# Encoder layer with three gated mixers, convolutional feed-forward and final normalisation

A Trainium2 kernel in Tile, and a series of changes to it. Each change is traced through the code, then its result is given.

The kernel runs one encoder layer over 272 tokens, with the weights of all projections but the eight gate columns in `wif` arriving as 128 × 128 blocks in one fixed order. `Stream` loads slabs of eight blocks by DMA, splits each on ScalarE and VectorE into a high part and a remainder, and `proj` adds three matmuls per block into a PSUM bank. `proj` puts its evacuation in `deferred`; each new slab calls `tick()`, which issues everything in `deferred` and then one step of a generator from `background`, alternating between the two foremost. Attention and the `ml_gen` heads run as such generators between the projections. Tile supplies the semaphores and gives each tile a slot of its tag, so tiles that share a tag such as `y0`, `y1`, `m0` or `acc` follow one another as the earlier one is released.

## The inputs

The reference program's inputs, by name, type and shape:

~~~text
x: float32 [1, 256, 2048]
meta: float32 [16, 2048]
norm_mix: float32 [1, 2048]
w_in: float32 [1, 2048, 13320]
conv_a: float32 [1, 3, 512]
b_if: float32 [1, 2, 4]
ml_norm: float32 [1, 1024]
da_lambda: float32 [1, 4, 64]
da_norm: float32 [1, 128]
w_br_a: float32 [1, 512, 2048]
w_br_m: float32 [1, 1024, 2048]
w_br_d: float32 [1, 512, 2048]
w_out: float32 [1, 2048, 2048]
norm_ffn: float32 [1, 2048]
w_up: float32 [1, 2048, 11264]
conv_ffn: float32 [1, 3, 5632]
conv_ffn_b: float32 [1, 5632]
w_down: float32 [1, 5632, 2048]
norm_f: float32 [2048]
~~~

## The kernel

This version passes the check below.

~~~python
from collections import deque
from contextlib import ExitStack
import numpy as np
import concourse.bass as bass
import concourse.tile as tile
from concourse import mybir
from concourse._compat import with_exitstack
F32 = mybir.dt.float32
F32R = mybir.dt.float32r
AF = mybir.ActivationFunctionType
ALU = mybir.AluOpType
PSUM = bass.MemoryType.PSUM
P = 128
DM = 2048
KT = DM // P
NMETA = 16
SEQ = 256
TOK = NMETA + SEQ
SKIP = NMETA - 2
TQ = TOK - SKIP
NH = 4
FF = 5632
FT = FF // P
FG = 2
FGT = FT // FG
EPS = 1e-6
NEG = -1.0e30
LAM_INIT = 0.2
BLK = 8
KTILES = [(0, 16), (16, 128), (144, 128)]
QTILES = [(14, 2, 16), (16, 128, 144), (144, 128, 272)]
ORIGIN = [15, 79, 207]
C_AX, C_AB, C_AC, C_Q, C_K, C_V, C_O = 0, 4, 8, 12, 20, 28, 36
COL_IF = 5632
COL_D = COL_IF + 2 * NH
def _const_layout():
    off, o = {}, 0
    for name, n in (
        ("mlm0", 17), ("mlm1", 145), ("mlm2", 273),
        ("dam0", 16), ("dam1", 144), ("dam2", 272),
        ("nt0_0", 17), ("nt1_0", 145), ("nt1_1", 145),
        ("nt2_0", 273), ("nt2_1", 273), ("nt2_2", 273),
        ("sel", NH * 128),
    ):
        off[name] = (o, n)
        o += n
    return off, o
COFF, CW = _const_layout()
def _constants():
    c = np.zeros((P, CW), np.float32)
    def put(name, a):
        o, n = COFF[name]
        c[: a.shape[0], o : o + n] = a
    for i, (q0, nq, nk) in enumerate(QTILES):
        t = q0 + np.arange(nq)[:, None]
        s = np.arange(nk)[None, :]
        put(f"mlm{i}", np.concatenate([np.zeros((nq, 1)), np.where(s <= t, 0.0, NEG)], 1).astype(np.float32))
        cid = lambda a: np.where(a < NMETA, 0, 1 + (a - NMETA) // 64)
        put(f"dam{i}", np.where(cid(s) <= cid(t), 0.0, NEG).astype(np.float32))
        for k, (k0, n) in enumerate(KTILES):
            if k0 >= nk:
                continue
            tt = k0 + np.arange(n)[:, None]
            ss = np.arange(-1, nk)[None, :]
            a = (tt <= ORIGIN[i]).astype(np.float32) - (tt <= ss).astype(np.float32)
            put(f"nt{i}_{k}", a)
    sel = np.zeros((NH, NH, 128), np.float32)
    for h in range(NH):
        sel[h, h] = 1.0
    put("sel", sel.reshape(NH, -1))
    return c
VEC = {}
VW = 0
for _n, _w in (("g_mix", KT), ("g_ffn", KT), ("g_f", KT), ("conv_a", 12), ("ml_norm", 8), ("da_norm", 1),
               ("conv_f", 3 * FT), ("conv_fb", FT), ("b_if", 8), ("lam", 256)):
    VEC[_n] = (VW, _w)
    VW += _w
def _jobs():
    jobs = []
    base_d = [("w_in", COL_D + i * 128) for i in range(12)]
    w = lambda i: ("w_in", i * 128)
    ga = lambda b, ct: ("w_in", COL_D + 1536 + b * DM + ct * 128)
    for h in range(NH):
        for part in range(3):
            jobs.append((base_d[part * 4 + h], 0, KT))
    for i in range(4):
        for c in (C_AX, C_AC, C_AB):
            jobs.append((w(c + i), 0, KT))
    for ct in range(KT):
        jobs.append((ga(0, ct), 0, KT))
        jobs.append((("w_br_a", ct * 128), 0, 4))
    for h in range(NH):
        for c in (C_Q, C_K, C_V, C_O):
            for j in range(2):
                jobs.append((w(c + 2 * h + j), 0, KT))
    for ct in range(KT):
        jobs.append((ga(2, ct), 0, KT))
        jobs.append((("w_br_d", ct * 128), 0, 4))
    for ct in range(KT):
        jobs.append((ga(1, ct), 0, KT))
        jobs.append((("w_br_m", ct * 128), 0, 8))
    for ct in range(KT):
        jobs.append((("w_out", ct * 128), 0, KT))
    for g in range(FG):
        for f in range(g * FGT, (g + 1) * FGT):
            jobs.append((("w_up", f * 128), 0, KT))
            jobs.append((("w_up", FF + f * 128), 0, KT))
        for ct in range(KT):
            jobs.append((("w_down", ct * 128), g * FGT, FGT))
    return jobs
NBLOCK = sum(j[2] for j in _jobs())
NSLAB = -(-NBLOCK // BLK)
class Stream:
    def __init__(self, nc, pools, src, tick, ahead, nraw):
        self.nc, self.src, self.tick = nc, src, tick
        self.praw, self.psplit = pools
        self.ahead, self.nraw = ahead, nraw
        self.raw, self.part = {}, {}
        self.nload = self.nsplit = self.n = 0
    def load_to(self, i):
        while self.nload < min(i, NSLAB):
            t = self.praw.tile([P, BLK * P], F32, tag="raw", name="w_raw")
            self.nc.sync.dma_start(t, self.src[self.nload])
            self.raw[self.nload] = t
            self.nload += 1
    def split_to(self, i):
        while self.nsplit < min(i, NSLAB):
            s = self.nsplit
            self.load_to(s + 1)
            raw = self.raw.pop(s)
            hi = self.psplit.tile([P, BLK * P], F32R, tag="hi", name="w_hi")
            lo = self.psplit.tile([P, BLK * P], F32R, tag="lo", name="w_lo")
            self.nc.scalar.copy(hi, raw)
            self.nc.vector.tensor_tensor(lo, raw, hi.bitcast(F32), op=ALU.subtract)
            self.part[s] = (hi, lo)
            self.nsplit += 1
            self.load_to(s + 1 + self.nraw)
    def block(self):
        s, j = divmod(self.n, BLK)
        self.n += 1
        if j == 0:
            self.split_to(s + 1 + self.ahead)
            self.part.pop(s - 1, None)
            self.tick()
        hi, lo = self.part[s]
        return hi[:, j * P : (j + 1) * P], lo[:, j * P : (j + 1) * P]
@with_exitstack
def encoder_layer_kernel(ctx: ExitStack, tc, xT, wst, wif, vecs, eye, consts, outT):
    nc = tc.nc
    V, S, G, T = nc.vector, nc.scalar, nc.gpsimd, nc.tensor
    base = ctx.enter_context(tc.tile_pool(name="base", bufs=1))
    praw = ctx.enter_context(tc.tile_pool(name="praw", bufs=5))
    psplit = ctx.enter_context(tc.tile_pool(name="psplit", bufs=4))
    small = ctx.enter_context(tc.tile_pool(name="small", bufs=6))
    work = ctx.enter_context(tc.tile_pool(name="work", bufs=2))
    pmm = ctx.enter_context(tc.tile_pool(name="pmm", bufs=3, space=PSUM))
    psc = ctx.enter_context(tc.tile_pool(name="psc", bufs=3, space=PSUM))
    ptr = ctx.enter_context(tc.tile_pool(name="ptr", bufs=2, space=PSUM))
    def bank(pool, tag):
        return pool.tile([P, 512], F32, tag=tag, name=tag)
    x_sb = base.tile([P, KT, TOK], F32, tag="acc", name="x_sb")
    vec = base.tile([P, VW], F32, name="vec")
    S.dma_start(vec, vecs)
    XC = 4
    for c in range(KT // XC):
        G.dma_start(x_sb[:, c * XC : (c + 1) * XC, :], xT[:, c * XC : (c + 1) * XC, :])
    ident = base.tile([P, P], F32, name="ident")
    ones = base.tile([P, P], F32, name="ones")
    S.dma_start(ident, eye)
    V.memset(ones, 1.0)
    nhalf = base.tile([P, 4], F32, name="nhalf")
    V.memset(nhalf, -0.5)
    def vs(name, i=0, n=1):
        o = VEC[name][0] + i
        return vec[:, o : o + n]
    deferred = deque()
    background = deque()
    NACT = 2
    def tick():
        while deferred:
            deferred.popleft()()
        if background:
            gens = [background[i] for i in range(min(NACT, len(background)))]
            g = gens[0]
            background.remove(g)
            try:
                next(g)
            except StopIteration:
                return
            background.insert(min(NACT - 1, len(background)), g)
    done = set()
    def mark(key, g):
        yield from g
        done.add(key)
    def drain(key=None):
        while background if key is None else key not in done:
            tick()
    stream = Stream(nc, (praw, psplit), wst, tick, ahead=3, nraw=5)
    def proj(K, xh, xl, ks, c0, c1, evac):
        ps = bank(pmm, "mm")
        o = ps[:, : c1 - c0]
        for i in range(K):
            wh, wl = stream.block()
            k = ks + i
            T.matmul(o, wh, xh[:, k, c0:c1], start=(i == 0), stop=False)
            T.matmul(o, wh, xl[:, k, c0:c1], start=False, stop=False)
            T.matmul(o, wl, xh[:, k, c0:c1], start=False, stop=(i == K - 1))
        deferred.append(lambda: evac(o))
    def split(hi, lo, src):
        S.copy(hi, src)
        V.tensor_tensor(lo, src, hi.bitcast(F32), op=ALU.subtract)
    def split_scaled(hi, lo, src, g):
        S.activation(hi, src, AF.Copy, scale=g)
        V.scalar_tensor_tensor(lo, src, g, hi.bitcast(F32), op0=ALU.mult, op1=ALU.subtract)
    def rstd_cols(acc, cols, out):
        ps = bank(ptr, "tr")
        n = len(cols)
        for j, (a, m) in enumerate(cols):
            T.matmul(ps[:m, j : j + 1], acc[:, a : a + m], ones[:, 0:1], start=True, stop=True)
        ms = small.tile([P, 4], F32, tag="ms", name="ms")
        V.memset(ms, 1.0)
        for j, (a, m) in enumerate(cols):
            V.tensor_scalar(ms[:m, j : j + 1], ps[:m, j : j + 1], 1.0 / DM, EPS, op0=ALU.mult, op1=ALU.add)
        G.tensor_tensor(out[:, :n], ms[:, :n], nhalf[:, :n], op=ALU.pow)
    def rstd_rows(cols, r, out):
        ps = bank(ptr, "tr")
        n = 0
        for j, (a, m) in enumerate(cols):
            dg = small.tile([P, P], F32, tag="dg", name="dg", bufs=2)
            V.tensor_scalar(dg[:m, :m], ident[:m, :m], r[:m, j : j + 1], None, op0=ALU.mult)
            T.matmul(ps[:, a : a + m], ones[:m, :], dg[:m, :m], start=True, stop=True)
            n = max(n, a + m)
        V.tensor_copy(out, ps[:, :n])
    uh = base.tile([P, KT, TOK], F32R, tag="uh", name="uh")
    ul = base.tile([P, KT, TOK], F32R, tag="ul", name="ul")
    mstack = ExitStack()
    mixl = ExitStack()
    ymp = mstack.enter_context(tc.tile_pool(name="ymp", bufs=1))
    sqa = ymp.tile([P, XC, TOK], F32, tag="y0", name="sqa")
    R = base.tile([P, TOK], F32, name="R")
    rcol = base.tile([P, 4], F32, name="rcol")
    stream.load_to(5)
    for k in range(KT):
        split_scaled(uh[:, k, :], ul[:, k, :], x_sb[:, k, :], vs("g_mix", k))
        if k == 3:
            stream.split_to(1)
    for c in range(KT // XC):
        xc = x_sb[:, c * XC : (c + 1) * XC, :]
        if c == 0:
            S.activation(sqa, xc, AF.Square)
        else:
            sq = ymp.tile([P, XC, TOK], F32, tag="y1", name="sq")
            S.activation(sq, xc, AF.Square)
            G.tensor_tensor(sqa, sqa, sq, op=ALU.add)
    G.tensor_tensor(sqa[:, 0:2, :], sqa[:, 0:2, :], sqa[:, 2:4, :], op=ALU.add)
    G.tensor_tensor(sqa[:, 0, :], sqa[:, 0, :], sqa[:, 1, :], op=ALU.add)
    def rows_gen():
        rstd_cols(sqa[:, 0, :], KTILES, rcol)
        rstd_rows(KTILES, rcol, R)
    deferred.append(rows_gen)
    merged = None
    mix = mixl.enter_context(tc.tile_pool(name="mix", bufs=1))
    mwork = mixl.enter_context(tc.tile_pool(name="mwork", bufs=2))
    cst = mix.tile([P, CW], F32, name="cst")
    S.dma_start(cst, consts)
    def cc(name, rows=P, a=0, n=None):
        o, w = COFF[name]
        return cst[:rows, o + a : o + (w if n is None else a + n)]
    lamp = small.tile([P, 64], F32, tag="lamp", name="lamp", bufs=2)
    lam2 = mix.tile([P, 2], F32, name="lam2")
    nlam = mix.tile([P, 1], F32, name="nlam")
    dn = mix.tile([P, 1], F32, name="dn")
    def lam_setup():
        for j in range(2):
            V.scalar_tensor_tensor(lamp, vs("lam", 128 * j, 64), 1.0, vs("lam", 128 * j + 64, 64),
                                   op0=ALU.mult, op1=ALU.mult, accum_out=lam2[:, j : j + 1])
        S.activation(lam2, lam2, AF.Exp)
        V.tensor_tensor(nlam, lam2[:, 1:2], lam2[:, 0:1], op=ALU.subtract)
        V.tensor_scalar(nlam, nlam, LAM_INIT, None, op0=ALU.subtract)
        V.tensor_scalar(dn, vs("da_norm"), 1.0 - LAM_INIT, None, op0=ALU.mult)
    dqk = ymp.tile([P, NH, TQ + TOK], F32, tag="y0", name="dqk")
    dva = ymp.tile([P, NH, 3, P], F32, tag="y1", name="dva")
    dq = [dqk[:, h, :TQ] for h in range(NH)]
    dk = [dqk[:, h, TQ:] for h in range(NH)]
    dv = [dva[:, h] for h in range(NH)]
    ydh = mix.tile([P, NH, TQ], F32R, name="ydh")
    ydl = mix.tile([P, NH, TQ], F32R, name="ydl")
    def evac_scaled(dst, c0, c1):
        return lambda ps: V.tensor_tensor(dst, ps, R[:, c0:c1], op=ALU.mult)
    def transpose_keys(src, nk, nq, tag):
        ps = bank(ptr, "tr")
        dst = mwork.tile([P, 3, P], F32, tag=tag, name=tag)
        n = 0
        for j, (k0, m) in enumerate(KTILES):
            if k0 < nk:
                T.transpose(ps[:m, j * P : j * P + nq], src[:nq, k0 : k0 + m], ident[:nq, :nq])
                n += 1
        v3 = ps[:, 0 : 3 * P].rearrange("p (j q) -> p j q", j=3)
        V.tensor_copy(dst[:16, 0, :nq], v3[:16, 0, :nq])
        if n > 1:
            S.copy(dst[:, 1:n, :nq], v3[:, 1:n, :nq])
        return dst, n
    def to_tokens(src, dst):
        ps = bank(ptr, "tr")
        for j, (k0, m) in enumerate(KTILES):
            T.transpose(ps[:m, j * P : (j + 1) * P], src[:, k0 : k0 + m], ident)
        v3 = ps[:, 0 : 3 * P].rearrange("p (j q) -> p j q", j=3)
        V.tensor_copy(dst[:16, 0, :], v3[:16, 0, :])
        S.copy(dst[:, 1:3, :], v3[:, 1:3, :])
    def v_evac(dst):
        def f(ps):
            vt = mwork.tile([P, TOK], F32, tag="vt", name="vt")
            V.tensor_tensor(vt, ps, R, op=ALU.mult)
            def g():
                to_tokens(vt, dst)
                return
                yield
            background.appendleft(g())
        return f
    def diff_gen(h, i):
        q0, nq, nk = QTILES[i]
        a = q0 - SKIP
        mx = small.tile([P, 2], F32, tag="mx", name="mx")
        rs = small.tile([P, 2], F32, tag="rs", name="rs")
        pm = []
        for m in range(2):
            ps = bank(psc, "sc")
            r = slice(64 * m, 64 * m + 64)
            T.matmul(ps[:nq, :nk], dq[h][r, a : a + nq], dk[h][r, :nk], start=True, stop=True)
            p = mwork.tile([P, TOK], F32, tag=f"p{m}", name=f"p{m}")
            V.tensor_tensor_reduce(p[:nq, :nk], ps[:nq, :nk], cc(f"dam{i}", nq), 1.0, NEG,
                                   op0=ALU.add, op1=ALU.max, accum_out=mx[:nq, m : m + 1])
            pm.append(p)
        V.tensor_scalar(mx[:nq], mx[:nq], -0.125, None, op0=ALU.mult)
        for m in range(2):
            S.activation(pm[m][:nq, :nk], pm[m][:nq, :nk], AF.Exp, bias=mx[:nq, m : m + 1], scale=0.125,
                         accum_out=rs[:nq, m : m + 1])
        V.reciprocal(rs[:nq], rs[:nq])
        V.tensor_tensor(rs[:nq, 1:2], rs[:nq, 1:2], nlam[:nq], op=ALU.mult)
        V.tensor_scalar(pm[0][:nq, :nk], pm[0][:nq, :nk], rs[:nq, 0:1], None, op0=ALU.mult)
        V.scalar_tensor_tensor(pm[0][:nq, :nk], pm[1][:nq, :nk], rs[:nq, 1:2], pm[0][:nq, :nk],
                               op0=ALU.mult, op1=ALU.add)
        yield
        aT, n = transpose_keys(pm[0], nk, nq, "aT")
        yield
        ps = bank(ptr, "tr")
        for j in range(n):
            m = KTILES[j][1]
            T.matmul(ps[:nq, :P], aT[:m, j, :nq], dv[h][:m, j, :], start=(j == 0), stop=(j == n - 1))
        o = mwork.tile([P, P], F32, tag="hs", name="o")
        os_ = mwork.tile([P, P], F32, tag="hsq", name="os")
        ss = small.tile([P, 2], F32, tag="ss", name="ss")
        S.copy(o[:nq], ps[:nq, :P])
        S.activation(os_[:nq], o[:nq], AF.Square, accum_out=ss[:nq, 0:1])
        V.tensor_scalar(ss[:nq, 1:2], ss[:nq, 0:1], 1.0 / P, EPS, op0=ALU.mult, op1=ALU.add)
        G.tensor_tensor(ss[:nq, 0:1], ss[:nq, 1:2], nhalf[:nq, 0:1], op=ALU.pow)
        V.tensor_scalar(os_[:nq], o[:nq], ss[:nq, 0:1], None, op0=ALU.mult)
        yield
        ps = bank(ptr, "tr")
        T.transpose(ps[:, :nq], os_[:nq, :], ident[:nq, :nq])
        split_scaled(ydh[:, h, a : a + nq], ydl[:, h, a : a + nq], ps[:, :nq], dn)
    def job16(c0, c1, evac):
        proj(KT, uh, ul, 0, c0, c1, evac)
    deferred.append(lam_setup)
    for h in range(NH):
        job16(SKIP, TOK, evac_scaled(dq[h], SKIP, TOK))
        job16(0, TOK, evac_scaled(dk[h], 0, TOK))
        job16(0, TOK, v_evac(dv[h]))
        for i in (2, 1, 0):
            background.append(mark(("d", h, i), diff_gen(h, i)))
    yah = mix.tile([P, 4, TQ], F32R, tag="m0", name="yah")
    yal = mix.tile([P, 4, TQ], F32R, tag="m1", name="yal")
    NA = TQ + 2
    A0 = SKIP - 2
    for i in range(4):
        ax = mwork.tile([P, NA], F32, tag="ax", name="ax")
        pa = mwork.tile([P, NA], F32, tag="pa", name="pa")
        ya = mwork.tile([P, TQ], F32, tag="ya", name="ya")
        job16(A0, TOK, evac_scaled(ax, A0, TOK))
        def ac(ps, ax=ax, pa=pa, ya=ya, i=i):
            V.tensor_tensor(pa, ps, R[:, A0:TOK], op=ALU.mult)
            V.tensor_tensor(pa, pa, ax, op=ALU.mult)
            V.tensor_scalar(ya, pa[:, 0:TQ], vs("conv_a", i), None, op0=ALU.mult)
            for j in (1, 2):
                V.scalar_tensor_tensor(ya, pa[:, j : j + TQ], vs("conv_a", 4 * j + i), ya, op0=ALU.mult, op1=ALU.add)
        def ab(ps, ax=ax, ya=ya, i=i):
            V.tensor_tensor(ax[:, :TQ], ps, R[:, SKIP:TOK], op=ALU.mult)
            V.tensor_tensor(ya, ya, ax[:, :TQ], op=ALU.mult)
            split(yah[:, i, :], yal[:, i, :], ya)
        job16(A0, TOK, ac)
        job16(SKIP, TOK, ab)
    merged = base.tile([P, KT, TQ], F32, tag="acc", name="merged")
    def gate(ct, K, bh, bl, done):
        sg = work.tile([P, TQ], F32, tag="sg", name="sg")
        def ge(ps):
            V.tensor_tensor(sg, ps, R[:, SKIP:TOK], op=ALU.mult)
            S.activation(sg, sg, AF.Sigmoid)
        job16(SKIP, TOK, ge)
        proj(K, bh, bl, 0, 0, TQ, lambda ps: done(ct, sg, ps))
    def first(ct, sg, ps):
        V.tensor_tensor(merged[:, ct, :], ps, sg, op=ALU.mult)
    def second(ct, sg, ps):
        V.tensor_tensor(sg, ps, sg, op=ALU.mult)
        V.tensor_tensor(merged[:, ct, :], merged[:, ct, :], sg, op=ALU.add)
    for ct in range(KT):
        gate(ct, 4, yah, yal, first)
    wif_raw = mix.tile([P, KT, 8], F32, name="wif_raw")
    wifh = mix.tile([P, KT, 8], F32R, name="wifh")
    wifl = mix.tile([P, KT, 8], F32R, name="wifl")
    S.dma_start(wif_raw, wif)
    lif = mix.tile([P, 3, 8], F32, name="lif")
    crow = [mix.tile([NH, 1 + q[2]], F32, name=f"crow{i}") for i, q in enumerate(QTILES)]
    nb = mix.tile([P, 3, NH], F32, name="nb")
    def gates_gen():
        split(wifh, wifl, wif_raw)
        V.memset(lif, 0.0)
        yield
        ps = bank(ptr, "tr")
        for j, (k0, m) in enumerate(KTILES):
            o = ps[:m, 8 * j : 8 * j + 8]
            for k in range(KT):
                T.matmul(o, uh[:, k, k0 : k0 + m], wifh[:, k, :], start=(k == 0), stop=False)
                T.matmul(o, ul[:, k, k0 : k0 + m], wifh[:, k, :], start=False, stop=False)
                T.matmul(o, uh[:, k, k0 : k0 + m], wifl[:, k, :], start=False, stop=(k == KT - 1))
            V.scalar_tensor_tensor(lif[:m, j, :], o, rcol[:m, j : j + 1], vs("b_if", 0, 8)[:m],
                                   op0=ALU.mult, op1=ALU.add)
        f = lif[:, :, 4:8]
        y = small.tile([P, 3, 4], F32, tag="lsy", name="lsy")
        z = small.tile([P, 3, 4], F32, tag="lsz", name="lsz")
        z2 = small.tile([P, 3, 4], F32, tag="lsz2", name="lsz2")
        V.tensor_scalar(z, f, -1.0, None, op0=ALU.mult)
        V.tensor_tensor(y, f, z, op=ALU.min)
        S.activation(y, y, AF.Exp)
        V.tensor_scalar(z, y, 2.0, None, op0=ALU.add)
        V.reciprocal(z, z)
        V.tensor_tensor(z, z, y, op=ALU.mult)
        V.tensor_tensor(z2, z, z, op=ALU.mult)
        V.tensor_scalar(y, z2, 1.0 / 17, 1.0 / 15, op0=ALU.mult, op1=ALU.add)
        for d in (13, 11, 9, 7, 5, 3, 1):
            V.tensor_tensor(y, y, z2, op=ALU.mult)
            V.tensor_scalar(y, y, 1.0 / d, None, op0=ALU.add)
        V.tensor_tensor(y, y, z, op=ALU.mult)
        V.tensor_scalar(f, f, 0.0, None, op0=ALU.min)
        V.scalar_tensor_tensor(f, y, -2.0, f, op0=ALU.mult, op1=ALU.add)
        yield
        for i, (q0, nq, nk) in enumerate(QTILES):
            ps = bank(ptr, "tr")
            kk = [j for j in range(3) if KTILES[j][0] < nk]
            for j in kk:
                m = KTILES[j][1]
                T.matmul(ps[:NH, : 1 + nk], lif[:m, j, 4:8], cc(f"nt{i}_{j}", m), start=(j == 0), stop=False)
            for j in kk:
                k0, m = KTILES[j]
                T.matmul(ps[:NH, 1 + k0 : 1 + k0 + m], lif[:m, j, 0:4], ident[:m, :m], start=False, stop=(j == kk[-1]))
            V.tensor_copy(crow[i], ps[:NH, : 1 + nk])
            ps = bank(ptr, "tr")
            for j in kk:
                m = KTILES[j][1]
                T.matmul(ps[:nq, :NH], cc(f"nt{i}_{j}", m, 1 + q0, nq), lif[:m, j, 4:8], start=(j == 0), stop=(j == kk[-1]))
            V.tensor_copy(nb[:nq, i, :], ps[:nq, :NH])
            yield
    qh, kh, vh, soh, ym = {}, {}, {}, {}, {}
    def ml_gen(h, i):
        q0, nq, nk = QTILES[i]
        a = q0 - SKIP
        st = small.tile([P, 8], F32, tag="st", name="st")
        nm, den, em, r, ss = (st[:nq, j : j + 1] for j in range(5))
        cps = bank(psc, "sc")
        T.matmul(cps[:nq, : 1 + nk], cc("sel", NH, h * P, nq), crow[i], start=True, stop=True)
        qk = bank(psc, "sc")
        for j in range(2):
            T.matmul(qk[:nq, :nk], qh[h][:, j, a : a + nq], kh[h][:, j, :nk], start=(j == 0), stop=(j == 1))
        w = mwork.tile([P, 1 + TOK], F32, tag="p0", name="w")
        V.tensor_tensor_reduce(w[:nq, : 1 + nk], cps[:nq, : 1 + nk], cc(f"mlm{i}", nq), 1.0, NEG,
                               op0=ALU.add, op1=ALU.max, accum_out=nm)
        V.tensor_scalar(nm, nm, -1.0, None, op0=ALU.mult)
        S.activation(w[:nq, 1 : 1 + nk], w[:nq, 1 : 1 + nk], AF.Exp, bias=nm)
        S.activation(em, nb[:nq, i, h : h + 1], AF.Exp, bias=nm)
        V.scalar_tensor_tensor(w[:nq, 1 : 1 + nk], qk[:nq, :nk], 1.0 / 16, w[:nq, 1 : 1 + nk],
                               op0=ALU.mult, op1=ALU.mult, accum_out=den)
        V.scalar_tensor_tensor(r, den, -1.0, den, op0=ALU.mult, op1=ALU.max)
        V.tensor_tensor(r, r, em, op=ALU.max)
        V.reciprocal(r, r)
        yield
        sT, n = transpose_keys(w[:, 1:], nk, nq, "aT")
        yield
        ps = bank(ptr, "tr")
        for j in range(n):
            m = KTILES[j][1]
            T.matmul(ps[:nq, :256], sT[:m, j, :nq], vh[h][:m, j, :], start=(j == 0), stop=(j == n - 1))
        hs = mwork.tile([P, 256], F32, tag="hs", name="hs")
        h2 = mwork.tile([P, 256], F32, tag="hsq", name="hsq")
        S.activation(hs[:nq], ps[:nq, :256], AF.Copy, scale=r)
        S.activation(h2[:nq], hs[:nq], AF.Square, accum_out=ss)
        V.tensor_scalar(em, ss, 1.0 / 256, EPS, op0=ALU.mult, op1=ALU.add)
        G.tensor_tensor(ss, em, nhalf[:nq, 0:1], op=ALU.pow)
        V.tensor_scalar(h2[:nq], hs[:nq], ss, None, op0=ALU.mult)
        yield
        ps = bank(ptr, "tr")
        for j in range(2):
            T.transpose(ps[:, j * P : j * P + nq], h2[:nq, j * P : (j + 1) * P], ident[:nq, :nq])
        y = mwork.tile([P, 2, P], F32, tag="p1", name="ymt")
        V.tensor_tensor(y[:, :, :nq], ps[:, 0:256].rearrange("p (j q) -> p j q", j=2)[:, :, :nq],
                        soh[h][:, :, a : a + nq], op=ALU.mult)
        if not ym:
            drain(("d", NH - 1, 0))
            ym["h"] = ymp.tile([P, 8, TQ], F32R, tag="y0", name="ymh")
            ym["l"] = ymp.tile([P, 8, TQ], F32R, tag="y1", name="yml")
        ymh, yml = ym["h"], ym["l"]
        split(ymh[:, 2 * h : 2 * h + 2, a : a + nq], yml[:, 2 * h : 2 * h + 2, a : a + nq], y[:, :, :nq])
    qk_sb = [(mix.tile([P, 4, TQ], F32, tag=f"m{2 * j}", name=f"qh{j}"),
              mix.tile([P, 4, TOK], F32, tag=f"m{2 * j + 1}", name=f"kh{j}")) for j in range(2)]
    background.append(gates_gen())
    for h in range(NH):
        if h > 1:
            drain(("m", h - 2, 0))
        qh[h], kh[h] = (t[:, 2 * (h % 2) : 2 * (h % 2) + 2, :] for t in qk_sb[h // 2])
        vh[h] = mix.tile([P, 3, 256], F32, tag="vh", name=f"vh{h}", bufs=2)
        soh[h] = mix.tile([P, 2, TQ], F32, tag="so", name=f"so{h}", bufs=2)
        for j in range(2):
            job16(SKIP, TOK, evac_scaled(qh[h][:, j, :], SKIP, TOK))
        for j in range(2):
            job16(0, TOK, evac_scaled(kh[h][:, j, :], 0, TOK))
        for j in range(2):
            job16(0, TOK, v_evac(vh[h][:, :, j * P : (j + 1) * P]))
        for j in range(2):
            def oe(ps, h=h, j=j):
                so = soh[h][:, j, :]
                V.tensor_tensor(so, ps, R[:, SKIP:TOK], op=ALU.mult)
                S.activation(so, so, AF.Sigmoid)
                V.tensor_scalar(so, so, vs("ml_norm", 2 * h + j), None, op0=ALU.mult)
            job16(SKIP, TOK, oe)
        for i in (2, 1, 0):
            deferred.append(lambda h=h, i=i: background.append(mark(("m", h, i), ml_gen(h, i))))
    for ct in range(KT):
        gate(ct, 4, ydh, ydl, second)
    tick()
    drain()
    mixl.close()
    mh_stack = mstack
    mhp = mh_stack.enter_context(tc.tile_pool(name="mhp", bufs=1))
    mh = mhp.tile([P, KT, TQ], F32R, name="mh")
    ml = mhp.tile([P, KT, TQ], F32R, name="ml")
    def third(ct, sg, ps):
        second(ct, sg, ps)
        split(mh[:, ct, :], ml[:, ct, :], merged[:, ct, :])
    for ct in range(KT):
        gate(ct, 8, ym["h"], ym["l"], third)
    tick()
    h2 = base.tile([P, KT, TQ], F32, tag="acc", name="h2")
    fh = base.tile([P, KT, TOK], F32R, tag="uh", name="fh")
    fl = base.tile([P, KT, TOK], F32R, tag="ul", name="fl")
    acc = base.tile([P, TQ], F32, name="acc2")
    R2 = base.tile([P, TQ], F32, name="R2")
    rc2 = base.tile([P, 4], F32, name="rc2")
    for ct in range(KT):
        xr = mhp.tile([P, TQ], F32, tag="xr", name="xr", bufs=3)
        nc.sync.dma_start(xr, xT[:, ct, SKIP:TOK])
        def oe(ps, ct=ct, xr=xr):
            h = h2[:, ct, :]
            V.tensor_tensor(h, ps, xr, op=ALU.add)
            split_scaled(fh[:, ct, :TQ], fl[:, ct, :TQ], h, vs("g_ffn", ct))
            if ct == 0:
                S.activation(acc, h, AF.Square)
            else:
                sq = mhp.tile([P, TQ], F32, tag="sq2", name="sq2", bufs=2)
                S.activation(sq, h, AF.Square)
                G.tensor_tensor(acc, acc, sq, op=ALU.add)
        proj(KT, mh, ml, 0, 0, TQ, oe)
    F_TILES = [(0, 128), (128, 128), (256, 2)]
    def r2():
        rstd_cols(acc, F_TILES, rc2)
        rstd_rows(F_TILES, rc2, R2)
    deferred.append(r2)
    while deferred:
        deferred.popleft()()
    mstack.close()
    actp = ctx.enter_context(tc.tile_pool(name="actp", bufs=1))
    fwork = ctx.enter_context(tc.tile_pool(name="fwork", bufs=2))
    A = {}
    def up_a(f, t):
        def e(ps):
            a = fwork.tile([P, TQ], F32, tag="fa", name="fa")
            V.tensor_tensor(a, ps, R2, op=ALU.mult)
            V.tensor_scalar(t, a[:, 2:TQ], vs("conv_f", 2 * FT + f), vs("conv_fb", f), op0=ALU.mult, op1=ALU.add)
            for j in (1, 0):
                V.scalar_tensor_tensor(t, a[:, j : j + SEQ], vs("conv_f", j * FT + f), t, op0=ALU.mult, op1=ALU.add)
            S.activation(t, t, AF.Gelu)
        return e
    def up_b(f, t):
        def e(ps):
            b = fwork.tile([P, SEQ], F32, tag="fb", name="fb")
            V.tensor_tensor(b, ps, R2[:, 2:TQ], op=ALU.mult)
            V.tensor_tensor(b, b, t, op=ALU.mult)
            split(A["h"][:, f % FGT, :], A["l"][:, f % FGT, :], b)
        return e
    acc3 = base.tile([P, SEQ], F32, name="acc3")
    for g in range(FG):
        for f in range(g * FGT, (g + 1) * FGT):
            t = fwork.tile([P, SEQ], F32, tag="ft", name="ft")
            proj(KT, fh, fl, 0, 0, TQ, up_a(f, t))
            if f == g * FGT:
                A["h"] = actp.tile([P, FGT, SEQ], F32R, tag="ah", name="ah")
                A["l"] = actp.tile([P, FGT, SEQ], F32R, tag="al", name="al")
            proj(KT, fh, fl, 0, 2, TQ, up_b(f, t))
        def down(ct, g=g):
            def e(ps):
                h = h2[:, ct, 2:TQ]
                V.tensor_tensor(h, ps, h, op=ALU.add)
                if g < FG - 1:
                    return
                if ct == 0:
                    S.activation(acc3, h, AF.Square)
                else:
                    sq = fwork.tile([P, TQ], F32, tag="sq2", name="sq2")
                    S.activation(sq[:, :SEQ], h, AF.Square)
                    G.tensor_tensor(acc3, acc3, sq[:, :SEQ], op=ALU.add)
                S.activation(h, h, AF.Copy, scale=vs("g_f", ct))
            return e
        for ct in range(KT):
            proj(FGT, A["h"], A["l"], 0, 0, SEQ, down(ct))
    while deferred:
        deferred.popleft()()
    rc3 = base.tile([P, 4], F32, name="rc3")
    R3 = base.tile([P, SEQ], F32, name="R3")
    O_TILES = [(0, 128), (128, 128)]
    rstd_cols(acc3, O_TILES, rc3)
    rstd_rows(O_TILES, rc3, R3)
    for c in range(KT // 4):
        eng = G if c == 3 else V
        hv = h2[:, 4 * c : 4 * c + 4, 2:TQ]
        eng.tensor_tensor(hv, hv, R3.unsqueeze(1).broadcast_to([P, 4, SEQ]), op=ALU.mult)
        (nc.sync, S)[c % 2].dma_start(outT[:, 4 * c : 4 * c + 4, :], hv)
def kernel(**inputs):
    import concourse.bacc as _bacc
    import concourse.tile as _tile
    from concourse.bass_utils import run_bass_kernel_spmd as _run
    a = {k: np.asarray(v) for k, v in inputs.items()}
    f32 = np.float32
    x = np.concatenate([a["meta"], a["x"][0]], axis=0)
    xT = np.ascontiguousarray(x.T.reshape(KT, P, TOK).transpose(1, 0, 2))
    w = {"w_in": a["w_in"][0], "w_br_a": a["w_br_a"][0], "w_br_m": a["w_br_m"][0], "w_br_d": a["w_br_d"][0],
         "w_out": a["w_out"][0], "w_up": a["w_up"][0], "w_down": a["w_down"][0]}
    wst = np.zeros((NSLAB, P, BLK * P), f32)
    b = 0
    for (name, c0), k0, K in _jobs():
        for k in range(k0, k0 + K):
            s, j = divmod(b, BLK)
            wst[s, :, j * P : (j + 1) * P] = w[name][k * P : (k + 1) * P, c0 : c0 + P]
            b += 1
    wif = np.ascontiguousarray(w["w_in"][:, COL_IF : COL_IF + 8].reshape(KT, P, 8).transpose(1, 0, 2))
    cols = lambda v: v.reshape(-1, P).T
    conv = lambda v: np.concatenate([cols(v[j]) for j in range(3)], axis=1)
    rows = lambda v: np.broadcast_to(v.reshape(1, -1), (P, v.size))
    vecs = np.ascontiguousarray(np.concatenate([
        cols(a["norm_mix"][0]), cols(a["norm_ffn"][0]), cols(a["norm_f"]),
        conv(a["conv_a"][0]), cols(a["ml_norm"][0]), cols(a["da_norm"][0]),
        conv(a["conv_ffn"][0]), cols(a["conv_ffn_b"][0]),
        rows(a["b_if"][0]), rows(a["da_lambda"][0]),
    ], axis=1))
    nc = _bacc.Bacc("TRN2", target_bir_lowering=False, num_devices=1)
    arrays, args = {}, []
    for name, v in (("xT", xT), ("wst", wst), ("wif", wif), ("vecs", vecs), ("eye", np.eye(P, dtype=f32)), ("consts", _constants())):
        arrays[f"in_{name}"] = v
        args.append(nc.dram_tensor(f"in_{name}", v.shape, mybir.dt.from_np(v.dtype), kind="ExternalInput").ap())
    args.append(nc.dram_tensor("out_0", (P, KT, SEQ), F32, kind="ExternalOutput").ap())
    with _tile.TileContext(nc) as tc:
        encoder_layer_kernel(tc, *args)
    r = _run(nc, [arrays], core_ids=[0])
    o = np.asarray(r.results[0]["out_0"])
    return np.ascontiguousarray(o.transpose(2, 1, 0).reshape(1, SEQ, DM))
~~~

## The check

Each version is built for the chip and then run in the instruction-level simulator with its race detector on. The run must end, and the outputs must be finite and agree with the reference within bounds. A version can fail by a data race (a PSUM bank conflict among them), a semaphore race, a deadlock, NaN or inf, wrong values, a read of memory that it has not written, or a refusal by the build. The simulator fills memory that was never written with NaN and refuses most reads of bytes that still belong to an earlier tile. Tile gives a tile its slot at its first write; tiles of one tag take their slots in the order in which the code first writes them, while other ready work may be reordered; a deadlock over slots is found when the kernel is built.

## Change 1, to the kernel above

~~~diff
--- before.py
+++ after.py
@@ -503,7 +503,6 @@
         V.tensor_tensor(y[:, :, :nq], ps[:, 0:256].rearrange("p (j q) -> p j q", j=2)[:, :, :nq],
                         soh[h][:, :, a : a + nq], op=ALU.mult)
         if not ym:
-            drain(("d", NH - 1, 0))
             ym["h"] = ymp.tile([P, 8, TQ], F32R, tag="y0", name="ymh")
             ym["l"] = ymp.tile([P, 8, TQ], F32R, tag="y1", name="yml")
         ymh, yml = ym["h"], ym["l"]
@@ -512,8 +511,6 @@
               mix.tile([P, 4, TOK], F32, tag=f"m{2 * j + 1}", name=f"kh{j}")) for j in range(2)]
     background.append(gates_gen())
     for h in range(NH):
-        if h > 1:
-            drain(("m", h - 2, 0))
         qh[h], kh[h] = (t[:, 2 * (h % 2) : 2 * (h % 2) + 2, :] for t in qk_sb[h // 2])
         vh[h] = mix.tile([P, 3, 256], F32, tag="vh", name=f"vh{h}", bufs=2)
         soh[h] = mix.tile([P, 2, TQ], F32, tag="so", name=f"so{h}", bufs=2)
@@ -580,7 +577,7 @@
     A = {}
     def up_a(f, t):
         def e(ps):
-            a = fwork.tile([P, TQ], F32, tag="fa", name="fa")
+            a = work.tile([P, TQ], F32, tag="fa", name="fa")
             V.tensor_tensor(a, ps, R2, op=ALU.mult)
             V.tensor_scalar(t, a[:, 2:TQ], vs("conv_f", 2 * FT + f), vs("conv_fb", f), op0=ALU.mult, op1=ALU.add)
             for j in (1, 0):
@@ -589,7 +586,7 @@
         return e
     def up_b(f, t):
         def e(ps):
-            b = fwork.tile([P, SEQ], F32, tag="fb", name="fb")
+            b = work.tile([P, SEQ], F32, tag="fb", name="fb")
             V.tensor_tensor(b, ps, R2[:, 2:TQ], op=ALU.mult)
             V.tensor_tensor(b, b, t, op=ALU.mult)
             split(A["h"][:, f % FGT, :], A["l"][:, f % FGT, :], b)
~~~

The change removes the two keyed `drain` calls, before `ymh`/`yml` are made and at the start of later heads, and moves `fa` and `fb` from `fwork` to `work`. Two things are to be checked: whether every `diff_gen` has issued its last read of `dqk` and `dva` before `ymh` and `yml` are written, and whether `ml_gen` of head `h-2` has finished before `vh` and `so` are rewritten.

`diff_gen` is the only reader of `dqk` and `dva`. Its three `yield`s make four ticks and each head adds one `to_tokens` step, so four heads take 4 × (3 × 4 + 1) = 52 steps. `block()` ticks once per 8-block slab. Head 0 fills slabs 0–5, and the steps occupy slabs 6–57. The first `ml_gen` is queued at slab 104 and, alternating with the second, reaches `if not ym:` at slab 110. Every old read is issued by then.

The `ml_gen` heads start at slab 88 and span 16 slabs each. Head 0's three generators take 12 steps from slab 104, plus two `to_tokens` steps of head 1, and end at slab 117. Head 2 first writes `vh` at 130 and `so` at 134. Head 1's end at 133, and head 3 starts at 136, so the reused slots have no reader left.

`work` grows to 2 × (1,056 + 1,056 + 1,024) = 6,272 B. The pools open with `mwork` total 209,856 B, under the 208 KiB (212,992 B) in the Trainium skill, "SBUF — State Buffer".

Verdict: it passes the check.

Result: the version passed the check.

## Change 2, to the kernel above

~~~diff
--- before.py
+++ after.py
@@ -188,12 +188,8 @@
             except StopIteration:
                 return
             background.insert(min(NACT - 1, len(background)), g)
-    done = set()
-    def mark(key, g):
-        yield from g
-        done.add(key)
-    def drain(key=None):
-        while background if key is None else key not in done:
+    def drain():
+        while background:
             tick()
     stream = Stream(nc, (praw, psplit), wst, tick, ahead=3, nraw=5)
     def proj(K, xh, xl, ks, c0, c1, evac):
@@ -367,7 +363,7 @@
         job16(0, TOK, evac_scaled(dk[h], 0, TOK))
         job16(0, TOK, v_evac(dv[h]))
         for i in (2, 1, 0):
-            background.append(mark(("d", h, i), diff_gen(h, i)))
+            background.append(diff_gen(h, i))
     yah = mix.tile([P, 4, TQ], F32R, tag="m0", name="yah")
     yal = mix.tile([P, 4, TQ], F32R, tag="m1", name="yal")
     NA = TQ + 2
@@ -503,7 +499,6 @@
         V.tensor_tensor(y[:, :, :nq], ps[:, 0:256].rearrange("p (j q) -> p j q", j=2)[:, :, :nq],
                         soh[h][:, :, a : a + nq], op=ALU.mult)
         if not ym:
-            drain(("d", NH - 1, 0))
             ym["h"] = ymp.tile([P, 8, TQ], F32R, tag="y0", name="ymh")
             ym["l"] = ymp.tile([P, 8, TQ], F32R, tag="y1", name="yml")
         ymh, yml = ym["h"], ym["l"]
@@ -512,8 +507,6 @@
               mix.tile([P, 4, TOK], F32, tag=f"m{2 * j + 1}", name=f"kh{j}")) for j in range(2)]
     background.append(gates_gen())
     for h in range(NH):
-        if h > 1:
-            drain(("m", h - 2, 0))
         qh[h], kh[h] = (t[:, 2 * (h % 2) : 2 * (h % 2) + 2, :] for t in qk_sb[h // 2])
         vh[h] = mix.tile([P, 3, 256], F32, tag="vh", name=f"vh{h}", bufs=2)
         soh[h] = mix.tile([P, 2, TQ], F32, tag="so", name=f"so{h}", bufs=2)
@@ -531,7 +524,7 @@
                 V.tensor_scalar(so, so, vs("ml_norm", 2 * h + j), None, op0=ALU.mult)
             job16(SKIP, TOK, oe)
         for i in (2, 1, 0):
-            deferred.append(lambda h=h, i=i: background.append(mark(("m", h, i), ml_gen(h, i))))
+            deferred.append(lambda h=h, i=i: background.append(ml_gen(h, i)))
     for ct in range(KT):
         gate(ct, 4, ydh, ydl, second)
     tick()
~~~

The change removes `mark`, the `done` set and both keyed `drain` calls, leaving a `drain` that ticks until `background` is empty. Two things are to be checked: whether `ml_gen` of head `h-2` has issued its last reads of `vh` and `so` before head `h` writes them, and whether all `diff_gen` work on `dqk` and `dva` is issued before `ymh` and `yml` take `y0` and `y1`.

`ml_gen` has three `yield`s, so four ticks, and a head queues three of them: 12 steps. `block()` ticks once per 8-block slab. Before the heads stand 192 + 192 + 320 = 704 blocks, so head 0 starts at slab 88, and its eight 16-block jobs span 16 slabs. `gates_gen` uses slabs 88–93. Head 0's generators are queued at slab 104; with head 1's two `to_tokens` steps, put first by `background.appendleft(g())`, they end at slab 117. Head 2 first writes `vh` at slab 130 and `so` at 134. Head 1's end at 133, and head 3 writes at 146 and 150. With `bufs=2`, the reused slot has no read left to issue.

Each `diff_gen` head brings 3 × 4 steps and one `to_tokens`, 52 for four heads. They start after head 0's 48 blocks and occupy slabs 6–57 without a gap. `ymh` and `yml` are first written at slab 110, in the fourth step of the first `ml_gen`, so all reads of `dqk` and `dva` precede them. The last `drain()` still empties `background` before `mixl.close()`.

Verdict: it passes the check.

Result: the version passed the check.

## Change 3, on top of change 2

~~~diff
--- before.py
+++ after.py
@@ -539,11 +539,10 @@
         split(mh[:, ct, :], ml[:, ct, :], merged[:, ct, :])
     for ct in range(KT):
         gate(ct, 8, ym["h"], ym["l"], third)
-    tick()
     h2 = base.tile([P, KT, TQ], F32, tag="acc", name="h2")
     fh = base.tile([P, KT, TOK], F32R, tag="uh", name="fh")
     fl = base.tile([P, KT, TOK], F32R, tag="ul", name="fl")
-    acc = base.tile([P, TQ], F32, name="acc2")
+    acc = base.tile([P, TQ], F32, name="acc")
     R2 = base.tile([P, TQ], F32, name="R2")
     rc2 = base.tile([P, 4], F32, name="rc2")
     for ct in range(KT):
~~~

The change removes the `tick()` after the third round of gates and names the running-squares tile `acc` in place of `acc2`. Two things are to be checked: whether the last `third` is issued before `mh` and `ml` at its column block are read and before `h2` is written, and whether the tile named `acc` can get its slot in `base` while `h2` is live.

The third round has 16 × (16 + 8) = 384 blocks and ends at block 1,920, where slab 240 begins. The last `third` then sits in `deferred`. The next `block()` call is the first of the output projection; there `j == 0`, so `self.tick()` issues `third` before the first `T.matmul`. Column block 15 of `mh` and `ml` is read at `i` = 15, and `h2` is first written by `oe` in the tick of slab 242. This place holds.

`base` has `bufs=1` and `h2` carries `tag="acc"`. The tile named `acc` has no tag, so its tag is `acc` as well: two tiles, one slot. `oe` at `ct == 0` writes `h2` first, then issues `S.activation(acc, h, AF.Square)`. The slot comes free only after `h2`'s last accessor, a store to `outT`. That store waits for `down`, `down` for `up_a` and `up_b`, these for `R2`, and `R2` for `rstd_cols(acc, F_TILES, rc2)`, which needs `acc`. The circle is closed. Two `sq2` slots and three `mm` slots fill behind it, and the build stops in a deadlock.

Verdict: it deadlocks.

Result: the version deadlocked.

~~~text
DeadlockException: Deadlock detected!
Tile acc_9164 (needed by I-9246, InstActivation from kernel.py::556) is waiting for a slot of tag 'acc' (without tag= or offset=, a tile's tag is its name) of pool 'base' (bufs=1); all of that tag's slots are held by h2_9161.
Tile sq2_9451 (needed by I-9452, InstActivation from kernel.py::559) is waiting for a slot of tag 'sq2' (without tag= or offset=, a tile's tag is its name) of pool 'mhp' (bufs=2); all of that tag's slots are held by sq2_9313, sq2_9382.
Tile mm_10501 (needed by I-10514, InstMatmult from kernel.py::201) is waiting for a slot of tag 'mm' (without tag= or offset=, a tile's tag is its name) of pool 'pmm' (bufs=3); all of that tag's slots are held by mm_10304, mm_10367, mm_10435.
[cut]
~~~

## Change 4, to the kernel above

~~~diff
--- before.py
+++ after.py
@@ -597,8 +597,13 @@
     acc3 = base.tile([P, SEQ], F32, name="acc3")
     for g in range(FG):
         for f in range(g * FGT, (g + 1) * FGT):
-            t = fwork.tile([P, SEQ], F32, tag="ft", name="ft")
+            t = work.tile([P, SEQ], F32, tag="ft", name="ft")
             proj(KT, fh, fl, 0, 0, TQ, up_a(f, t))
+            if f == 0:
+                while deferred:
+                    deferred.popleft()()
+                mstack.close()
+                actp = ctx.enter_context(tc.tile_pool(name="actp", bufs=1))
             if f == g * FGT:
                 A["h"] = actp.tile([P, FGT, SEQ], F32R, tag="ah", name="ah")
                 A["l"] = actp.tile([P, FGT, SEQ], F32R, tag="al", name="al")
@@ -612,7 +617,7 @@
                 if ct == 0:
                     S.activation(acc3, h, AF.Square)
                 else:
-                    sq = fwork.tile([P, TQ], F32, tag="sq2", name="sq2")
+                    sq = work.tile([P, TQ], F32, tag="sq2", name="sq2")
                     S.activation(sq[:, :SEQ], h, AF.Square)
                     G.tensor_tensor(acc3, acc3, sq[:, :SEQ], op=ALU.add)
                 S.activation(h, h, AF.Copy, scale=vs("g_f", ct))
~~~

The change moves `ft` and `sq2` from `fwork` to `work` and adds, after the first up projection, a flush of `deferred`, an `mstack.close()` and a new `actp` pool, keeping the earlier ones. Two things are to be checked: whether the second `mstack.close()` and second `actp` are valid beside the first, and whether `work` with its added tags fits in SBUF beside `mix` and `mwork`.

`mstack` is an `ExitStack`. Its first `close()` ends `ymp` and `mhp`; nothing is pushed on it afterwards, so the second has nothing to end. The second flush finds one entry, the evacuation of `up_a(0, t)`, and `r2` was issued by the first flush, so `R2` is written before it is read. The `if f == 0:` block stands before `A["h"]` is made, so both groups take `ah` and `al` from the second `actp`. The first `actp` holds no tile. The second needs 2 × 22 × 256 × 4 = 45,056 B, with `ymp`, `mix` and `mwork` closed.

`work` holds `sg`, `ft` and `sq2`: 2 × (1,056 + 1,024 + 1,056) = 6,272 B. Beside it stand `base` 60,672, `praw` 20,480, `psplit` 32,768, `small` 3,648, `ymp` 16,736, `mix` 49,184 and `mwork` 20,096. The sum is 209,856 B. The Trainium skill, "SBUF — State Buffer", gives 224 − 16 = 208 KiB, 212,992 B. The pools fit, and `bufs=2` for `ft` and `sq2` is what `fwork` gave them.

Verdict: it passes the check.

Result: the version passed the check.

## Change 5, to the kernel above

~~~diff
--- before.py
+++ after.py
@@ -367,7 +367,7 @@
         job16(0, TOK, evac_scaled(dk[h], 0, TOK))
         job16(0, TOK, v_evac(dv[h]))
         for i in (2, 1, 0):
-            background.append(mark(("d", h, i), diff_gen(h, i)))
+            background.append(diff_gen(h, i))
     yah = mix.tile([P, 4, TQ], F32R, tag="m0", name="yah")
     yal = mix.tile([P, 4, TQ], F32R, tag="m1", name="yal")
     NA = TQ + 2
@@ -503,7 +503,6 @@
         V.tensor_tensor(y[:, :, :nq], ps[:, 0:256].rearrange("p (j q) -> p j q", j=2)[:, :, :nq],
                         soh[h][:, :, a : a + nq], op=ALU.mult)
         if not ym:
-            drain(("d", NH - 1, 0))
             ym["h"] = ymp.tile([P, 8, TQ], F32R, tag="y0", name="ymh")
             ym["l"] = ymp.tile([P, 8, TQ], F32R, tag="y1", name="yml")
         ymh, yml = ym["h"], ym["l"]
@@ -512,8 +511,6 @@
               mix.tile([P, 4, TOK], F32, tag=f"m{2 * j + 1}", name=f"kh{j}")) for j in range(2)]
     background.append(gates_gen())
     for h in range(NH):
-        if h > 1:
-            drain(("m", h - 2, 0))
         qh[h], kh[h] = (t[:, 2 * (h % 2) : 2 * (h % 2) + 2, :] for t in qk_sb[h // 2])
         vh[h] = mix.tile([P, 3, 256], F32, tag="vh", name=f"vh{h}", bufs=2)
         soh[h] = mix.tile([P, 2, TQ], F32, tag="so", name=f"so{h}", bufs=2)
@@ -531,7 +528,7 @@
                 V.tensor_scalar(so, so, vs("ml_norm", 2 * h + j), None, op0=ALU.mult)
             job16(SKIP, TOK, oe)
         for i in (2, 1, 0):
-            deferred.append(lambda h=h, i=i: background.append(mark(("m", h, i), ml_gen(h, i))))
+            deferred.append(lambda h=h, i=i: background.append(ml_gen(h, i)))
     for ct in range(KT):
         gate(ct, 4, ydh, ydl, second)
     tick()
@@ -546,11 +543,10 @@
         split(mh[:, ct, :], ml[:, ct, :], merged[:, ct, :])
     for ct in range(KT):
         gate(ct, 8, ym["h"], ym["l"], third)
-    tick()
     h2 = base.tile([P, KT, TQ], F32, tag="acc", name="h2")
     fh = base.tile([P, KT, TOK], F32R, tag="uh", name="fh")
     fl = base.tile([P, KT, TOK], F32R, tag="ul", name="fl")
-    acc = base.tile([P, TQ], F32, name="acc2")
+    acc = base.tile([P, TQ], F32, name="acc")
     R2 = base.tile([P, TQ], F32, name="R2")
     rc2 = base.tile([P, 4], F32, name="rc2")
     for ct in range(KT):
~~~

The change removes both keyed `drain` calls, the `mark` wrappers and the `tick()` after the third gates, and names the running-squares tile `acc` in place of `acc2`. Two things are to be checked: whether the tile named `acc` can get a slot in `base` while `h2` holds its own, and whether every `diff_gen` has read `dqk` and `dva` before `ymh` and `yml` are written.

`acc = base.tile([P, TQ], F32, name="acc")` has no tag, so its tag is its name, the tag that `h2` was given by `tag="acc"`. `base` has `bufs=1`: one slot. In the first `oe`, `V.tensor_tensor(h, ps, xr, op=ALU.add)` writes `h2` and takes it. Then `S.activation(acc, h, AF.Square)` needs a slot of the same tag while it reads `h2`, so `h2` cannot be released before the instruction that waits for the release. The later `oe` and `down` calls and the stores to `outT` hold `h2` as well.

Without `acc`, `r2` cannot write `R2`, and three up projections keep all three `mm` slots. The adds into `acc` keep both `sq2` slots, and the weight stream's `hi` and `raw` slots fill behind them. The build ends in a deadlock.

`diff_gen` takes four ticks; with one `to_tokens` per head, four heads need 52 steps, in slabs 6–57. `ymh` and `yml` are first written at slab 110, so that place holds. The removed `tick()` costs nothing either: `block()` at block 1,920 has `j == 0` and flushes the last `third`.

Verdict: it deadlocks.

Result: the version deadlocked.

~~~text
DeadlockException: Deadlock detected!
Tile acc_9164 (needed by I-9246, InstActivation from kernel.py::560) is waiting for a slot of tag 'acc' (without tag= or offset=, a tile's tag is its name) of pool 'base' (bufs=1); all of that tag's slots are held by h2_9161.
Tile sq2_9451 (needed by I-9452, InstActivation from kernel.py::563) is waiting for a slot of tag 'sq2' (without tag= or offset=, a tile's tag is its name) of pool 'mhp' (bufs=2); all of that tag's slots are held by sq2_9313, sq2_9382.
Tile mm_10501 (needed by I-10514, InstMatmult from kernel.py::205) is waiting for a slot of tag 'mm' (without tag= or offset=, a tile's tag is its name) of pool 'pmm' (bufs=3); all of that tag's slots are held by mm_10304, mm_10367, mm_10435.
[cut]
~~~

## Change 6, to the kernel above

~~~diff
--- before.py
+++ after.py
@@ -367,7 +367,7 @@
         job16(0, TOK, evac_scaled(dk[h], 0, TOK))
         job16(0, TOK, v_evac(dv[h]))
         for i in (2, 1, 0):
-            background.append(mark(("d", h, i), diff_gen(h, i)))
+            background.append(diff_gen(h, i))
     yah = mix.tile([P, 4, TQ], F32R, tag="m0", name="yah")
     yal = mix.tile([P, 4, TQ], F32R, tag="m1", name="yal")
     NA = TQ + 2
@@ -503,7 +503,6 @@
         V.tensor_tensor(y[:, :, :nq], ps[:, 0:256].rearrange("p (j q) -> p j q", j=2)[:, :, :nq],
                         soh[h][:, :, a : a + nq], op=ALU.mult)
         if not ym:
-            drain(("d", NH - 1, 0))
             ym["h"] = ymp.tile([P, 8, TQ], F32R, tag="y0", name="ymh")
             ym["l"] = ymp.tile([P, 8, TQ], F32R, tag="y1", name="yml")
         ymh, yml = ym["h"], ym["l"]
@@ -512,8 +511,6 @@
               mix.tile([P, 4, TOK], F32, tag=f"m{2 * j + 1}", name=f"kh{j}")) for j in range(2)]
     background.append(gates_gen())
     for h in range(NH):
-        if h > 1:
-            drain(("m", h - 2, 0))
         qh[h], kh[h] = (t[:, 2 * (h % 2) : 2 * (h % 2) + 2, :] for t in qk_sb[h // 2])
         vh[h] = mix.tile([P, 3, 256], F32, tag="vh", name=f"vh{h}", bufs=2)
         soh[h] = mix.tile([P, 2, TQ], F32, tag="so", name=f"so{h}", bufs=2)
@@ -546,7 +543,6 @@
         split(mh[:, ct, :], ml[:, ct, :], merged[:, ct, :])
     for ct in range(KT):
         gate(ct, 8, ym["h"], ym["l"], third)
-    tick()
     h2 = base.tile([P, KT, TQ], F32, tag="acc", name="h2")
     fh = base.tile([P, KT, TOK], F32R, tag="uh", name="fh")
     fl = base.tile([P, KT, TOK], F32R, tag="ul", name="fl")
~~~

The change removes both keyed `drain` calls, the `mark` wrapper around `diff_gen` and the `tick()` after the third round of gates. Two things are to be checked: whether `ml_gen` of head `h-2` has finished with `vh` and `so` before head `h` writes them, and whether the last `third` is issued before its block of `mh` and `ml` is read and `h2` is written.

Each `ml_gen` has three `yield`s and takes four ticks, 12 for a head. A head's eight projections of 16 blocks give 16 ticks, and the first head starts at block 704, slab 88. Head 0's generators enter `background` at slab 104 and, with two `to_tokens` steps of head 1 between them, finish at slab 117. Head 2 starts at slab 120, writing `vh` first at 130 and `so` at 134. Head 1's finish at 133, before head 3 starts at 136. The old readers are all issued first. The 52 steps that use `dqk` and `dva` end at slab 57, and `ymh` is written from slab 110.

The third gates end at block 1,920, a multiple of 8, with the last `third` in `deferred`. The next `block()`, in the first `proj(KT, mh, ml, 0, 0, TQ, oe)`, has `j == 0` and calls `self.tick()` before it returns any weights. So `third` is issued before every matmul on `mh` and `ml`. `h2` is first written by `oe`, two slabs later, after the last use of `merged`.

Verdict: it passes the check.

Result: the version passed the check.

## Change 7, on top of change 2

~~~diff
--- before.py
+++ after.py
@@ -539,7 +539,6 @@
         split(mh[:, ct, :], ml[:, ct, :], merged[:, ct, :])
     for ct in range(KT):
         gate(ct, 8, ym["h"], ym["l"], third)
-    tick()
     h2 = base.tile([P, KT, TQ], F32, tag="acc", name="h2")
     fh = base.tile([P, KT, TOK], F32R, tag="uh", name="fh")
     fl = base.tile([P, KT, TOK], F32R, tag="ul", name="fl")
@@ -573,7 +572,7 @@
     A = {}
     def up_a(f, t):
         def e(ps):
-            a = fwork.tile([P, TQ], F32, tag="fa", name="fa")
+            a = work.tile([P, TQ], F32, tag="fa", name="fa")
             V.tensor_tensor(a, ps, R2, op=ALU.mult)
             V.tensor_scalar(t, a[:, 2:TQ], vs("conv_f", 2 * FT + f), vs("conv_fb", f), op0=ALU.mult, op1=ALU.add)
             for j in (1, 0):
@@ -582,7 +581,7 @@
         return e
     def up_b(f, t):
         def e(ps):
-            b = fwork.tile([P, SEQ], F32, tag="fb", name="fb")
+            b = work.tile([P, SEQ], F32, tag="fb", name="fb")
             V.tensor_tensor(b, ps, R2[:, 2:TQ], op=ALU.mult)
             V.tensor_tensor(b, b, t, op=ALU.mult)
             split(A["h"][:, f % FGT, :], A["l"][:, f % FGT, :], b)
@@ -590,8 +589,13 @@
     acc3 = base.tile([P, SEQ], F32, name="acc3")
     for g in range(FG):
         for f in range(g * FGT, (g + 1) * FGT):
-            t = fwork.tile([P, SEQ], F32, tag="ft", name="ft")
+            t = work.tile([P, SEQ], F32, tag="ft", name="ft")
             proj(KT, fh, fl, 0, 0, TQ, up_a(f, t))
+            if f == 0:
+                while deferred:
+                    deferred.popleft()()
+                mstack.close()
+                actp = ctx.enter_context(tc.tile_pool(name="actp", bufs=1))
             if f == g * FGT:
                 A["h"] = actp.tile([P, FGT, SEQ], F32R, tag="ah", name="ah")
                 A["l"] = actp.tile([P, FGT, SEQ], F32R, tag="al", name="al")
@@ -605,7 +609,7 @@
                 if ct == 0:
                     S.activation(acc3, h, AF.Square)
                 else:
-                    sq = fwork.tile([P, TQ], F32, tag="sq2", name="sq2")
+                    sq = work.tile([P, TQ], F32, tag="sq2", name="sq2")
                     S.activation(sq[:, :SEQ], h, AF.Square)
                     G.tensor_tensor(acc3, acc3, sq[:, :SEQ], op=ALU.add)
                 S.activation(h, h, AF.Copy, scale=vs("g_f", ct))
~~~

The change removes the `tick()` after the third gates, moves `fa`, `fb`, `ft` and `sq2` to `work`, and adds a flush, an `mstack.close()` and another `actp` after the first up projection. Two things are to be checked: whether the last `third` is issued before its block of `mh` and `ml` is read, and whether the enlarged `work` fits in SBUF while `ymp`, `mix` and `mwork` are open.

The third gates end at block 1,536 + 384 = 1,920, where slab 240 begins, with the last `third` in `deferred`. The next `block()` is in the output projection; `j == 0` there, so `self.tick()` issues `third` before the first matmul on `mh` and `ml`. This place holds.

`work` is opened on `ctx` and stays open to the end, so the slots of all its tags stand beside `mix` and `mwork`. With each slot padded to 32 B, `sg`, `fa` and `sq2` are 1,056 B and `fb` and `ft` 1,024 B; two of each make 10,432 B. The other pools take `base` 60,672, `praw` 20,480, `psplit` 32,768, `small` 3,648, `ymp` 16,736 and `mix` 49,184. Together that is 193,920 B.

The nine tags of `mwork` sum to 10,048 B, doubled by `bufs=2` to 20,096 B. The total is 214,016 B. The Trainium skill, "SBUF — State Buffer", has 224 KiB less 16 KiB of scratch, 212,992 B. `mwork`, the last pool opened in that phase, lacks over 1,000 B, and the build refuses it.

Verdict: the build refuses it.

Result: the version was refused by the build.

~~~text
ValueError: Not enough space for pool "mwork" with 19.625 kb per partition, max_allocated=0 in MemoryType.SB. There was 18.46875 kb per partition left
  Pool allocated at kernel.py:259
  line 665, in kernel: encoder_layer_kernel(tc, *args)
~~~
